# A change to a kernel

A Trainium2 kernel in raw Bass. Each change is traced through the code before it is run; then its result is given, and at the end why.

## The inputs

From the reference program:

~~~python
D_MODEL = 1024
BATCH = 1
SEQ = 256
DEPTH = 2
GRID_W = 64
CTX_LEN = 256
NORM_EPS = 1e-6
RW_HEAD_DIM = 64
RW_DIM = D_MODEL // 2
RW_HEADS = RW_DIM // RW_HEAD_DIM
RW_LORA_W = 32
RW_LORA_A = 32
RW_LORA_G = 96
RW_GN_EPS = 64e-5
RW_COLS = 3 * RW_DIM + 2 * RW_LORA_W + 2 * RW_LORA_A + RW_LORA_G
RW_SPLITS = (RW_DIM, 2 * RW_DIM, 3 * RW_DIM, 3 * RW_DIM + 2 * RW_LORA_W, 3 * RW_DIM + 2 * RW_LORA_W + 2 * RW_LORA_A)
MB_HEAD_DIM = 64
MB_DIM = D_MODEL // 2
MB_HEADS = MB_DIM // MB_HEAD_DIM
MB_GROUPS = 2
MB_STATE = 128
MB_CONV = 5
MB_CHUNK = 128
MB_XBC = MB_DIM + 2 * MB_GROUPS * MB_STATE
MB_COLS = MB_DIM + MB_XBC + 2 * MB_HEADS
MB_SPLITS = (MB_DIM, MB_DIM + MB_XBC)
MIX_IN = RW_COLS + MB_COLS
MIX_OUT = RW_DIM + MB_DIM
NA_HEAD_DIM = 64
NA_HEADS = D_MODEL // NA_HEAD_DIM
NA_KH = 8
NA_KW = 16
NA_QB = 16
NA_KB = 32
D_FF = 2816
N_EXPERTS = 8
TOP_K = 2
CONV_WIDTH = 3
D_CONV = 512
N_DIFF_HEADS = 4
DIFF_QK_DIM = 64
DIFF_V_DIM = 128
N_FOURIER_GROUPS = 8
def setup_inputs(seed=0):
    out = dict(first_inputs(seed))
    for name, value in second_inputs(seed + 1).items():
        if name != "x":
            out[name + "_2"] = value
    return out
def setup_inputs(seed=0):
    import zlib
    import numpy as np
    out = dict(_drawn_inputs(seed))
    spreads = {}
    factors = {'rw_w_up': 5.039,
     'rw_k_k': 2.896,
     'rw_k_a': 2.956,
     'rw_gn_w': 5.097,
     'rw_gn_b': 19.76,
     'mb_conv_b': 4.258,
     'mb_d': 4.603,
     'mb_norm_w': 2.811,
     'na_rpb': 27.257,
     'moe_router_b': 17.977,
     'ctx_2': 3.707,
     'ada_b_2': 5.807,
     'lambda_qk_2': 8.0,
     'subln_g_2': 8.0}
    for name, (base, spread) in spreads.items():
        noise = np.random.default_rng([zlib.crc32(name.encode()), seed]).standard_normal(out[name].shape)
        drawn = base * np.exp(spread * noise) if base else spread * noise
        out[name] = jnp.asarray(drawn.astype(out[name].dtype))
    for name, factor in factors.items():
        out[name] = (out[name] * factor).astype(out[name].dtype)
    return out
~~~

## The kernel

This version passes the check below. Parts that the changes do not touch are left out, as marked.

~~~python
import math
from contextlib import ExitStack
import numpy as np
import concourse.bass as bass
from concourse import mybir
F32 = mybir.dt.float32
ALU = mybir.AluOpType
ACT = mybir.ActivationFunctionType
AX = mybir.AxisListType
P = 128
D = 1024
KT = D // P
TC = 256
TL = 256
T = TC + TL
NCH = T // P
CTX, LAT = slice(0, TC), slice(TC, T)
# ... lines 18 to 29 left out
NE = 8
# ... lines 31 to 34 left out
CAP, GROUPS_OF = 96, 3
EXTRA = 5
MRING, MCOLS, PART = 14, 1408, 352
DOWN = [(p, c) for p in range(2) for c in range(PART // 32)]
# ... lines 39 to 43 left out
ADA = 24
# ... lines 45 to 69 left out
CONSTS = [("ident", 128), ("mean", 128), ("head", 128), ("upper", 128), ("upper_in", 128),
# ... lines 71 to 73 left out
          ("first", 64), ("ones", 128), ("count", 128), ("heads", 128), ("one", 64)]
# ... lines 75 to 82 left out
def constants():
# ... lines 84 to 90 left out
    c["one"] = np.broadcast_to(np.arange(64) == 31, (P, 64))
# ... lines 92 to 130 left out
def plan_slots(w):
    slots, first = [], {}
    def add(name, source, k0, kt, cols):
        first[name] = len(slots)
        for n0, width in cols:
            src = source[k0:k0 + kt * P, n0:n0 + width].rearrange("(k p) n -> p k n", p=P)
            slots.append((kt, width, src))
    def by(start, n, width=256):
        return [(start + n0, min(width, n - n0)) for n0 in range(0, n, width)]
# ... lines 140 to 166 left out
class Counts:
# ... lines 168 to 171 left out
    def did(self, engine, *names):
        self.count[engine] = self.count.get(engine, 0) + 1
        for name in names:
            assert (engine, name) not in self.values, (engine, name)
            self.values[engine, name] = self.count[engine]
        return 1
    def at(self, engine, name):
        return 1 if self.known is None else self.known[engine, name]
    def now(self, engine):
        return self.count[engine]
# ... lines 182 to 186 left out
def build(nc, w, out, counts, stop="end"):
    did, at, now = counts.did, counts.at, counts.now
    PE, AC, VE = "tensor", "scalar", "vector"
    PEM, ACM, VEM = "tensor, experts", "scalar, experts", "vector, experts"
    slots, first = plan_slots(w)
    with ExitStack() as ctx:
# ... lines 193 to 197 left out
        def cut(t, start, *dims):
            n = int(np.prod(dims))
            ap = t[:, start:start + n]
            if len(dims) == 2:
                ap = ap.rearrange("p (a b) -> p a b", a=dims[0])
            if len(dims) == 3:
                ap = ap.rearrange("p (a b c) -> p a b c", a=dims[0], b=dims[1])
            if len(dims) == 4:
                ap = ap.rearrange("p (a b c d) -> p a b c d", a=dims[0], b=dims[1], c=dims[2])
            return ap
# ... lines 208 to 216 left out
        arena = sb("arena", 15872)
        bank = [ctx.enter_context(nc.psum_tensor(f"bank{b}", [P, 512], F32))[:, :] for b in range(8)]
# ... lines 219 to 232 left out
        pe_done, act_done, vec_done = sem("pe_done"), sem("act_done"), sem("vec_done")
        pe_moe, ac_moe, ve_moe = sem("pe_moe"), sem("ac_moe"), sem("ve_moe")
# ... lines 235 to 238 left out
        block_info = ctx.enter_context(nc.sbuf_tensor("block_info", [1, 16], mybir.dt.int32))[:, :]
# ... lines 240 to 248 left out
        ADA_COLS = 2048
# ... lines 250 to 304 left out
        bm = [take(m, 4, P) for m in ("w0", "v", "ring 1")]
        zt = take("v", 4, P)
        POWER_BANK, GROW_BANK = (7, 2), (3, 4)
        def half_of(t, i, p, half):
            return cut(t[i][:, p, :], 256 * half, 2, P)
        xs, us = take("mix", 2, P), take("mix", 2, P)
        stt_ = take("mix", 2, P)
        state = take("mix", 8, P)
        G = cut(arena, 0, FT, T)
        sg = [tmpA, tmpB]
        chunk = [cut(arena, FT * T + 1024 * i, 4, 256) for i in range(CHUNKS)]
        sums = [cut(mix_t, 512 * ((i + 4) % SUMS), 2, 256) for i in range(SUMS)]
        later_rows = arena[:, 15360:15872]
        ROWS_BANK, TURNED_BANK = 6, 7
        q1 = cut(arena, 0, KT, TL)
        k1 = cut(mix_t, 0, KT, T)
        v1 = cut(arena, 2048, NCH, D)
        rb = cut(arena, 6144, 16, 6 * GRID_W)
        prt = [arena[:, 12288 + T * i:12288 + T * i + T] for i in range(7)] + [tmpA]
        pr = [prt[0:2], prt[2:4]]
        pt = [[cut(t, 0, NCH, P) for t in prt[i:i + 2]] for i in (4, 6)]
# ... lines 326 to 332 stand in the diff
        pm, pgw = cut(arena, 6720, 2, CAP), cut(arena, 6912, GROUPS_OF, 2, P)
        sgm = [cut(arena, 7680 + PART * i, PART) for i in range(2)]
        atok = cut(arena, 8384, 2, D)
        m_slots = [ring_t[:, MCOLS * i:MCOLS * i + MCOLS] for i in range(12)]
        m_slots += [arena[:, 13056 + MCOLS * i:13056 + MCOLS * i + MCOLS] for i in range(2)]
        UP_BANKS = ((0, 1, 2, 3, 4, 5), (6, 7, 0, 1, 2, 3))
        Y_BANKS = (6, 7, 5)
        lg, gates, ge, rank, chosen = (cut(small, 16 * i, 2, NE) for i in range(5))
        cmp_, cm2 = cut(small, 80, 2, NE, NE), cut(small, 208, 2, NE, NE)
        mx, sm = small[:, 336:338], small[:, 338:340]
        place = cut(small, 340, 2, NE)
        over, order = small[:, 356:372], small[:, 372:388]
        posb, gateb = cut(small, 388, 2, 14), cut(small, 416, 2, 14)
        which, w_pick, info = cut(small, 444, EXTRA, 16), cut(small, 524, EXTRA, 16), small[:, 604:620]
        place_past = cut(small, 620, 2, 2, NE)
        gb = cut(arena, 0, 4, TL)
        gc = cut(arena, 1024, 4, TL)
        vp = cut(arena, 2048, 4, TL + 2)
        q2, k2 = cut(arena, 3080, 4, TL), cut(arena, 4104, 4, T)
        v2 = cut(arena, 6152, NCH, 512)
        p2 = cut(arena, 8200, 2, 2, T)
# ... lines 354 to 368 left out
        CENTRED = {st: hT if st == 13 else aT for st in (5, 6, 7, 8, 9, 10, 11, 12, 13)}
# ... lines 370 to 373 left out
        def _(sy):
# ... lines 375 to 381 left out
            def ada_pair_in(u):
# ... lines 383 to 386 left out
                k, n0 = 2 * (u % 4), ADA_COLS * (1 + u // 4)
                sy.dma_start(ada_pair, ada_src[:, k:k + 2, n0:n0 + ADA_COLS]).then_inc(ada_more, 16)
# ... lines 389 to 395 left out
            def chunk_in(i):
# ... lines 397 to 400 left out
                src = w[("w_ada", "ada_w_2")[b]][layer].rearrange("(k p) n -> p k n", p=P)
                n0 = 256 * (n % ADA)
                sy.dma_start(chunk[i % CHUNKS], src[:, 4 * half:4 * half + 4, n0:n0 + 256]
# ... lines 404 to 412 left out
            while s < len(slots):
# ... lines 414 to 443 left out
                    chunks_in += 1
                while (0 < chunks_in < 2 * len(GROUP_OF) and
                       GROUP_OF[(chunks_in - CHUNKS) // 2] - 1 <= tile_of(s - RING)):
                    chunk_in(chunks_in)
                    chunks_in += 1
                if s == first["qkv"] + RING:
                    sy.wait_ge(pe_done, at(PE, ("ffn out", KT - 1)))
                    sy.wait_ge(vec_done, at(VE, ("chunk", 2 * len(GROUP_OF) - 1)))
                    sy.dma_start(rb.rearrange("p h n -> p (h n)"), w["bias"]).then_inc(bias_in, 16)
                if s == first["moe"]:
                    for old in range(s - RING, s):
                        sy.wait_ge(pe_done, at(PE, ("slot", old)))
                    per = at(PEM, ("per", "moe"))
                    def taken(i):
                        return ("up", i // 16, i % 16 // 2) if i < 32 else ("down", i - 32)
                    def block_in(e, expert):
                        one = bass.ds(expert, 1)
                        for i in range(ITEMS):
                            prev = i - MRING if i >= MRING else i + MRING * (uses(i) - 1)
                            sy.wait_ge(pe_moe, e * per + (at(PEM, taken(prev)) - (per if i < MRING else 0)))
# ... lines 464 to 478 stand in the diff
                    sy.wait_ge(vec_done, at(VE, "blocks"))
                    blocks = sy.value_load(block_info[0:1, 13:14], min_val=NE, max_val=NE + EXTRA)
                    with sy.Fori(NE - 1, blocks) as e:
                        expert = sy.value_load(block_info[0:1, bass.ds(e, 1)], min_val=0,
                                               max_val=NE - 1)
                        block_in(e, expert)
                    sy.wait_ge(pe_moe, blocks * per + per)
                load(s)
                if s == first["qkv"] + 11:
                    sy.wait_ge(vec_done, at(VE, ("norm", 2, KT - 1)))
                    sy.dma_start(hT[:, :, CTX], w["ctx2T"].rearrange("(k p) n -> p k n", p=P)
                                 ).then_inc(ctx2_in, 16)
                s += 1
            sy.wait_ge(act_done, at(AC, ("norm", 12, KT - 1, 1)))
            sy.dma_start(out.rearrange("(k p) n -> p k n", p=P), hT[:, :, LAT]).then_inc(stored, 16)
            sy.wait_ge(stored, 16)
        @block.tensor
        def _(pe):
            mm = nc.tensor.matmul
            def full(s):
# ... lines 499 to 537 left out
            def ada_tiles(k, ws, first_k, last_k):
                for t in range(4):
                    i = mm(bank[7][32 * t:32 * t + 2, :], csil[:, 0, k, :], ws[:, 512 * t:512 * t + 512],
                           start=first_k, stop=last_k, skip_group_check=True)
                return i
            def ada_turned(r):
                pe.wait_ge(act_done, at(AC, ("ada rows", r)))
                pick = ident[0:98, :].rearrange("p (t c) -> p t c", c=32)[:, :, 0:2]
                for q in range(4):
                    i = mm(bank[6][:, 8 * q:8 * q + 8], ada_rows[:, q * P:q * P + P], pick,
                           start=True, stop=True, skip_group_check=True)
# ... lines 549 to 566 left out
            for half in range(2):
                s = first["zg"] + half
                ws = full(s)
                for c in range(NCH):
                    for k in range(KT):
                        if half == 0 and c == 0:
                            normed(0, k)
                        i = mm(bank[2 + c][:, half * 256:half * 256 + 256], aT[:, k, c * P:c * P + P],
                               ws[:, k, :], start=(k == 0), stop=(k == KT - 1),
                               skip_group_check=True)
# ... lines 577 to 579 left out
            for c in range(NCH):
                for k in range(KT):
                    i = mm(bank[6][:, 16 * c:16 * c + 16], aT[:, k, c * P:c * P + P], ws[:, k, :],
                           start=(k == 0), stop=(k == KT - 1), skip_group_check=True)
# ... lines 584 to 586 left out
            def turned(name, src, b, sources=4):
                for m in range(sources):
                    i = nc.tensor.transpose(bank[b][:, m * P:m * P + P], src(m), ident)
                i.then_inc(pe_done, did(PE, name))
            def rkv_tile(n):
                s, m = first["rkv"] + n // 2, 96 if RKV[n] == 13 else P
                ws = full(s)
                for k in range(KT):
                    i = mm(bank[RKV_BANK[n]][0:m, :], ws[:, k, n % 2 * P:n % 2 * P + m], aT[:, k, :],
                           start=(k == 0), stop=(k == KT - 1), skip_group_check=True)
# ... lines 597 to 606 left out
            for g in range(2):
                for c in range(NCH):
                    cs_ = slice(c * P, c * P + P)
                    i = mm(bank[g][:, c * P:c * P + P], xb[:, 4 + g, cs_], xb[:, 6 + g, cs_],
                           start=True, stop=True, skip_group_check=True)
# ... lines 612 to 614 left out
            for c in range(NCH):
                for d in range(2):
                    i = mm(bank[6][:, 16 * c + 8 * d:16 * c + 8 * d + 8],
                           const("upper_in" if d == 0 else "lower_in"), a_tok[:, c, d, :],
                           start=True, stop=True, skip_group_check=True)
            i.then_inc(pe_done, did(PE, "cs"))
            u = 0
            for d in range(2):
                for step in range(NCH):
# ... lines 624 to 630 left out
                    for h in range(8):
                        i = mm(bank[h // 4][:, (h % 4) * P:(h % 4) * P + P],
                               a_tok[:, c, d, h:h + 1].broadcast_to([P, P]),
                               const("upper_in" if d == 0 else "lower_in"),
                               start=True, stop=True, skip_group_check=True)
# ... lines 636 to 641 left out
                    if u == 6:
                        pe.wait_ge(vec_done, at(VE, ("mods", 1)))
                        pe.wait_ge(act_done, at(AC, ("kk sq", 3)))
                        for j in range(4):
                            i = mm(bank[6][32 * j:32 * j + 32, :], const("head")[:, 48:80], kk_sq[j],
                                   start=True, stop=True, skip_group_check=True)
# ... lines 648 to 650 left out
                    if step:
                        for g in range(2):
                            i = mm(bank[3][:, 256 * g:256 * g + 256], xb[:, 6 + g, cs_],
                                   st_m[:, 256 * g:256 * g + 256], start=True, stop=True,
                                   skip_group_check=True)
                        i.then_inc(pe_done, did(PE, ("y off", u)))
                    pe.wait_ge(vec_done, at(VE, ("mt", u)))
                    for h in range(8):
                        i = mm(bank[2][:, h * HD:h * HD + HD], mt[:, h, :],
                               xdt[:, c, h * HD:h * HD + HD], start=True, stop=True,
                               skip_group_check=True)
                    i.then_inc(pe_done, did(PE, ("y diag", u)))
                    pe.wait_ge(vec_done, at(VE, ("xd2", u)))
                    for g in range(2):
                        i = mm(bank[4][:, 256 * g:256 * g + 256], bt[:, c, g * P:g * P + P],
                               xd2[:, 256 * g:256 * g + 256], start=True, stop=True,
                               skip_group_check=True)
# ... lines 668 to 740 left out
            def grams(u):
                pe.wait_ge(act_done, at(AC, ("bkt", u)))
                for jj in range(2):
                    for banks, src in (((6, 1), bh), ((0, 5), kh)):
                        for q in range(2):
                            hp = slice(64 * q, 64 * q + 64)
                            i = mm(bank[banks[q]][:, 256 * jj:256 * jj + 256], src[hp, jj, :],
                                   ar[u % 2][hp, jj, :], start=True, stop=True, skip_group_check=True)
                i.then_inc(pe_done, did(PE, ("grams", u)))
            def grams_a(u):
                pe.wait_ge(vec_done, at(VE, ("bb", u, 1)))
                for jj in range(2):
                    for q in range(2):
                        hp = slice(64 * q, 64 * q + 64)
                        i = mm(bank[(6, 1)[q]][:, P * jj:P * jj + P], ar[u % 2][hp, jj, 0:P],
                               bh[hp, jj, :], start=True, stop=True, skip_group_check=True)
                i.then_inc(pe_done, did(PE, ("A", u)))
            def two(b, o, lhs, rhs):
                for m in range(2):
                    i = mm(bank[b][:, o + P * m:o + P * m + P], lhs[:, m, :], rhs[:, m, :],
                           start=True, stop=True, skip_group_check=True)
# ... lines 762 to 795 left out
            for u, (d, c, pg) in enumerate(UNITS):
# ... lines 797 to 824 left out
                for jj in range(2):
                    mm(bank[0][:, P * jj:P * jj + P], ar[u % 2][:, jj, 0:P],
                       sin_[u % 2][:, jj, :], start=True, stop=False,
                       skip_group_check=True)
                    for q in range(2):
                        h = 4 * pg + 2 * jj + q
                        i = mm(bank[0][:, P * jj + HD * q:P * jj + HD * q + HD],
                               kb[u % 2][:, 2 * q + jj, 0:P],
                               vt[:, c, h * HD:h * HD + HD],
                               start=False, stop=True, skip_group_check=True)
# ... lines 835 to 847 left out
                for jj in range(2):
                    mm(bank[5][:, P * jj:P * jj + P], ar[u % 2][:, jj, P:2 * P],
                       sin_[u % 2][:, jj, :], start=(jj == 0), stop=False, skip_group_check=True)
                    for q in range(2):
                        h = 4 * pg + 2 * jj + q
                        mm(bank[5][:, P * jj + HD * q:P * jj + HD * q + HD],
                           kb[u % 2][:, 2 * q + jj, P:2 * P], vt[:, c, h * HD:h * HD + HD],
                           start=False, stop=False, skip_group_check=True)
# ... lines 856 to 858 left out
                for jj in range(2):
                    for q in range(2):
                        i = mm(bank[0][:, P * jj + HD * q:P * jj + HD * q + HD],
                               half_of(TD, 0, q, 1)[:, jj, :], xs[:, jj, HD * q:HD * q + HD],
                               start=True, stop=True, skip_group_check=True)
# ... lines 864 to 867 left out
                for jj in range(2):
                    j = 2 * pg + jj
                    mm(bank[6][:, P * jj:P * jj + P], bkt[u % 2][:, jj, :], us[:, jj, :],
                       start=True, stop=False, skip_group_check=True)
                    i = mm(bank[6][:, P * jj:P * jj + P], bkt[u % 2][:, 2 + jj, :],
                           vt[:, c, j * P:j * P + P], start=False, stop=True,
                           skip_group_check=True)
                i.then_inc(pe_done, did(PE, ("s", u)))
                for jj in range(2):
                    for q in range(2):
                        i = mm(bank[5][:, P * jj + HD * q:P * jj + HD * q + HD],
                               bb[u % 2][:, 2 * q + jj, P:2 * P], us[:, jj, HD * q:HD * q + HD],
                               start=False, stop=True, skip_group_check=True)
                i.then_inc(pe_done, did(PE, ("y", u)))
            def mix_part(j, ks):
                sl = first["mix_out"] + j // 2
                ws = full(sl)
                for k in ks:
                    src = mix[:, k, :] if k < 4 else ym_t[:, k - 4, :]
                    if j == 0 and k < 4:
                        pe.wait_ge(vec_done, at(VE, "o_rw" if k == 3 else ("o_rw", k)))
                    i = mm(bank[MIX_BANKS[j % 5]], ws[:, k, j % 2 * P:j % 2 * P + P], src,
                           start=(k == 4), stop=(k == 3), skip_group_check=True)
# ... lines 891 to 907 left out
            def sum_up(g):
                for q in QUADS_OF[g]:
# ... lines 910 to 912 left out
                    for t in range(4):
                        n = 4 * q + t
                        pe.wait_ge(vec_done, at(VE, ("chunk", 2 * n + 1)))
                        i = mm(bank[ROWS_BANK][32 * t:32 * t + 32, :], const("one", 64)[:, 31 - m:63 - m],
                               sums[n % SUMS].rearrange("p s n -> p (s n)"), start=(m == 0), stop=(m == 5),
                               skip_group_check=True)
# ... lines 919 to 996 left out
            def values(u):
# ... lines 998 to 1000 left out
                for q in range(2):
                    pe.wait_ge(act_done, at(AC, ("pt1", u, q)))
                    hd, o = 2 * j + q, 128 * (u % 2) + 64 * q
                    for m in range(NCH):
                        i = mm(bank[6][:, o:o + HD], pt[u % 2][q][:, m, :], v1[:, m, hd * HD:hd * HD + HD],
                               start=(m == 0), stop=(m == NCH - 1), skip_group_check=True)
# ... lines 1007 to 1043 left out
            for c in range(2):
                for k in range(KT):
                    if c == 0:
                        normed(3, k)
                    i = mm(bank[1][:, 8 * c:8 * c + 8], aT[:, k, TC + c * P:TC + c * P + P],
                           ws[:, k, :], start=(k == 0), stop=(k == KT - 1), skip_group_check=True)
            i.then_inc(pe_done, did(PE, "router"))
            for n in range(4):
                c, f0 = n // 2, 4 * (n % 2)
                for m in range(4):
                    i = nc.tensor.transpose(bank[2 + n][:, m * P:m * P + P],
                                            aT[:, f0 + m, TC + c * P:TC + c * P + P], ident)
                i.then_inc(pe_done, did(PE, ("atok", n)))
            pe.wait_ge(vec_done, at(VE, "chosen"))
            mm(bank[6][:, 0:8], const("upper"), chosen[:, 0, :], start=True, stop=True,
               skip_group_check=True)
            mm(bank[6][:, 8:16], const("upper"), chosen[:, 1, :], start=True, stop=False,
               skip_group_check=True)
            mm(bank[6][:, 8:16], const("ones"), chosen[:, 0, :], start=False, stop=True,
               skip_group_check=True)
            for c in range(2):
                i = mm(bank[6][:, 16:24], const("ones"), chosen[:, c, :], start=(c == 0),
                       stop=(c == 1), skip_group_check=True)
# ... lines 1067 to 1077 stand in the diff
                    for g in range(GROUPS_OF):
                        for q in range(4):
                            tq = slice(32 * q, 32 * q + 32)
                            i = mm(bank[q][:, 256 * half:256 * half + 256], yp[tq, g, P * half:P * half + P],
                                   pgt[tq, g, :], start=(g == 0), stop=(g == GROUPS_OF - 1),
                                   skip_group_check=True)
                return i
            pe.wait_ge(vec_done, at(VE, "P first"))
            pe.wait_ge(act_done, at(AC, ("atok", 3)))
            gather().then_inc(pe_done, did(PE, "gather first"))
            def expert_block(e, mark):
                def of_act(name):
                    pe.wait_ge(ac_moe, e * aper + at(ACM, name))
                def of_act_last(name):
# ... lines 1092 to 1097 stand in the diff
                for p in range(2):
                    for k in range(KT):
# ... lines 1100 to 1106 stand in the diff
                                of_vec(("hid", 0, g - 1))
# ... lines 1108 to 1114 stand in the diff
                                i.then_inc(pe_moe, mark(PEM, ("gu", p, g), *([("up", p, k)] if g == 2 else [])))
                        if k < KT - 1:
                            i.then_inc(pe_moe, mark(PEM, ("up", p, k)))
                for n, (p, c) in enumerate(DOWN):
                    ws = landed(32 + n)
                    for g in range(GROUPS_OF):
                        if n == 0 and g == 0:
                            of_vec(("gT", 0, 2))
                            of_vec(("hid", 1, 0))
                        if c == 0 and p == 1:
                            of_vec(("gT", 1, g))
                        for q in range(4):
                            i = mm(bank[Y_BANKS[g]][32 * q:32 * q + 32, 0:256],
                                   gT[:, p, g, 32 * c:32 * c + 32],
                                   ws[:, 256 * q:256 * q + 256], start=(n == 0),
                                   stop=(n == len(DOWN) - 1), skip_group_check=True)
                    i.then_inc(pe_moe, mark(PEM, ("down", n)))
                    if n == 7:
                        of_vec(("hid", 1, 2))
                        of_act_last(("y", 2))
                        outputs_back().then_inc(pe_moe, mark(PEM, "back"))
                    if n == 14:
                        of_vec(("h", KT - 1))
                        of_vec("Pg")
                        for g in range(GROUPS_OF):
                            for c in range(2):
                                i = nc.tensor.transpose(bank[1 + g // 2][:, 256 * (g % 2) + c * P:
                                                                         256 * (g % 2) + c * P + P],
                                                        pgw[:, g, c, :], ident)
                        i.then_inc(pe_moe, mark(PEM, "gates turned"))
                    if n == 16:
                        of_vec("P")
                        gather().then_inc(pe_moe, mark(PEM, "gather"))
            def marked(engine, *names):
                return 1
            for e in range(NE - 1):
                expert_block(e, marked)
            pe.wait_ge(vec_done, at(VE, "blocks"))
            blocks = pe.value_load(block_info[0:1, 13:14], min_val=NE, max_val=NE + EXTRA)
            with pe.Fori(NE - 1, blocks) as e:
                expert_block(e, did)
            counts.values[PEM, ("per", "moe")] = counts.count[PEM] - per
            pe.wait_ge(ac_moe, blocks * aper + aper)
            outputs_back().then_inc(pe_done, did(PE, "back last"))
            squares_in(4, LAT)
            mean_after(5, 4)
            squares_in(5, LAT)
            product("in2", first["in2"], 8, aT, LAT, [2, 3],
                    lambda j: pe.wait_ge(act_done, at(AC, ("in2", j))), of=5)
            pe.wait_ge(act_done, at(AC, ("in2", 15)))
            pe.wait_ge(act_done, at(AC, ("norm", 13, KT - 1, 0)))
            def turn(n):
                src = q2[:, n, :] if n < 4 else k2[:, n - 4, LAT]
                if n >= 2:
                    pe.wait_ge(vec_done, at(VE, ("rope", n - 2)))
                if n >= 4:
                    pe.wait_ge(act_done, at(AC, ("k2", n - 4)))
                mm(bank[6 + n % 2][:, 0:TL], const("turn"), src, start=True, stop=True
                   ).then_inc(pe_done, did(PE, ("turn", n)))
            for half in range(2):
                s = first["in2"] + 8 + half
                ws = full(s)
                for t in range(2):
                    j = 2 * half + t
                    if j >= 2:
                        pe.wait_ge(act_done, at(AC, ("k2", j - 2)))
                    for k in range(KT):
# ... lines 1182 to 1215 left out
            def values2(w_):
# ... lines 1217 to 1221 left out
                for m in range(NCH):
                    i = mm(bank[6 + w_ % 2][:, o:o + P], pt2[:, w_ % 2, m, :], v2[:, m, hd * P:hd * P + P],
                           start=(m == 0), stop=(m == NCH - 1), skip_group_check=True)
# ... lines 1225 to 1273 left out
            for c in range(2):
                for g in range(0, KT, 2):
                    if n >= 2:
                        pe.wait_ge(act_done, at(AC, ("fab", n - 2)))
                    for m in range(2):
                        if c == 0:
                            normed(9, g + m)
                        i = mm(bank[2 + n % 2][:, 256 * m:256 * m + 256],
                               aT[:, g + m, TC + c * P:TC + c * P + P], const("cs128", 256),
                               start=True, stop=True, skip_group_check=True)
# ... lines 1284 to 1299 left out
        def _(ac):
            act = nc.scalar.activation
            def square(st, sl, k):
                src = CENTRED[st] if st in CENTRED else hT
                act(SQUARES[st][:, k, sl], src[:, k, sl], ACT.Square
# ... lines 1305 to 1324 left out
            def apply(st, sl):
                for k in range(KT):
                    ac.wait_ge(vec_done, at(VE, ("norm", st, k)))
                    for s in range(2):
# ... lines 1329 to 1339 left out
                        src = hT if st == 13 else aT
                        act(dst[:, k, SEQS[s]], src[:, k, SEQS[s]], ACT.Identity, bias=bias,
                            scale=scale).then_inc(act_done, did(AC, ("norm", st, k, s)))
            def copy(name, dst, src, scale=1.0):
                act(dst, src, ACT.Copy, scale=scale).then_inc(act_done, did(AC, name))
# ... lines 1345 to 1368 left out
            ac.wait_ge(act_done, now(AC))
            act(flat, flat, ACT.Exp, scale=-1.0).then_inc(act_done, did(AC, "exp abs"))
            ac.wait_ge(act_done, now(AC))
            act(flat, flat, ACT.Ln, bias=1.0).then_inc(act_done, did(AC, "ln"))
            act(a_neg, row("mb_a_log", 16), ACT.Exp).then_inc(act_done, did(AC, "a_neg"))
            def own(n):
                ac.wait_ge(pe_done, at(PE, ("rkv", n)))
                j = RKV[n]
                if j == 13:
                    act(llg[0:96, :], bank[RKV_BANK[n]][0:96, :], ACT.Copy, scale=mu0g[0:96, :]
                        ).then_inc(act_done, did(AC, ("own", n)))
                else:
                    dst = llw if j == 12 else (r_, k_, v_)[j // 4][:, j % 4, :]
                    act(dst, bank[RKV_BANK[n]], ACT.Copy, scale=mu0[:, j:j + 1]
# ... lines 1383 to 1429 left out
            for j in range(4):
                ac.wait_ge(pe_done, at(PE, ("ym turned", j)))
                act(ym_t[:, j, :], bank[LATE_BANKS[0][j]], ACT.Copy, scale=col("mb_norm_w", j)
# ... lines 1433 to 1536 left out
            weights(0)
            for u in range(len(NA_UNITS)):
                if u + 1 < len(NA_UNITS):
                    weights(u + 1)
                for q in range(2):
                    ac.wait_ge(pe_done, at(PE, ("pt1", u, q)))
                    copy(("pt1", u, q), pt[u % 2][q], cut(bank[4 + q], 0, NCH, P))
            for k in range(KT):
                ac.wait_ge(vec_done, at(VE, ("centre", 13, k)))
                square(13, CTX, k)
            for k in range(KT):
                if k == 4:
                    root(13, CTX)
                ac.wait_ge(vec_done, at(VE, ("na res", k)))
                square(3, LAT, k)
            norm(3, LAT)
            ac.wait_ge(vec_done, at(VE, "lg max"))
            act(small[:, 32:48], small[:, 32:48], ACT.Exp).then_inc(act_done, did(AC, "ge"))
            for n in range(4):
                ac.wait_ge(pe_done, at(PE, ("atok", n)))
                copy(("atok", n), atok[:, n // 2, 512 * (n % 2):512 * (n % 2) + 512], bank[2 + n])
# ... lines 1558 to 1569 stand in the diff
            act(small[:, 700:701], small[:, 604:605], ACT.Copy).then_inc(ac_moe, per)
            blocks = ac.value_load(block_info[0:1, 13:14], min_val=NE, max_val=NE + EXTRA)
            with ac.Fori(0, blocks) as e:
                def of_pe(name):
                    ac.wait_ge(pe_moe, e * pper + at(PEM, name))
                for p in range(2):
                    for g in range(GROUPS_OF):
                        n = GROUPS_OF * p + g
                        of_pe(("gu", p, g))
                        if n >= 2:
                            ac.wait_ge(ve_moe, e * vper + at(VEM, ("hid", (n - 2) // 3, (n - 2) % 3)))
                        act(sgm[n % 2], bank[UP_BANKS[p][2 * g]][:, 0:PART], ACT.Silu
                            ).then_inc(ac_moe, did(ACM, ("sg", p, g)))
# ... lines 1583 to 1590 stand in the diff
            counts.values[ACM, ("per", "moe")] = counts.count[ACM] - per
            squares_after(4, LAT, "moe res")
            norm(4, LAT)
            centred_squares(5, LAT)
            norm(5, LAT)
            for j in range(16):
                ac.wait_ge(pe_done, at(PE, ("in2", j)))
                src = bank[2 + j % 2][:, 0:TL]
                if j < 8:
                    copy(("in2", j), (gb if j < 4 else gc)[:, j % 4, :], src)
                elif j < 12:
                    copy(("in2", j), vp[:, j - 8, 1:TL + 1], src)
                else:
                    copy(("in2", j), q2[:, j - 12, :], src, HD ** -0.5)
            for j in range(4):
                ac.wait_ge(pe_done, at(PE, ("k2", j)))
                copy(("k2", j), k2[:, j, :], bank[2 + j % 2])
            for n in range(8):
                ac.wait_ge(pe_done, at(PE, ("v2", n)))
                copy(("v2", n), v2[:, n % 4, 256 * (n // 4):256 * (n // 4) + 256],
                     bank[4 + n % 2][:, 0:256])
# ... lines 1612 to 1657 left out
        def _(ve):
# ... lines 1659 to 1673 left out
            def scaled(st, sl):
# ... lines 1675 to 1677 left out
                ve.wait_ge(vec_done, now(VE))
                src = CENTRED[st] if st in CENTRED else hT
                dst = hT if st == 13 else aT
                for k in range(KT):
                    V.tensor_tensor(dst[:, k, sl], src[:, k, sl], tmpA[:, 0:n], ALU.mult
# ... lines 1683 to 1688 left out
            def op(name, ins):
                ins.then_inc(vec_done, did(VE, name))
                ve.wait_ge(vec_done, now(VE))
            def residual(name, j, src, gate, seqs):
                for s in seqs:
                    part = src[:, SEQS[s]] if len(seqs) == 2 else src
# ... lines 1695 to 1707 left out
            def scales(stages):
                ve.wait_ge(vec_done, now(VE))
# ... lines 1710 to 1721 left out
            def products_by_partition(ns):
                for n in ns:
                    b = LATER[n // ADA][0]
                    for k in range(KT):
# ... lines 1726 to 1728 left out
                        for s in range(2 if k else 0):
# ... lines 1730 to 1732 left out
                            else:
                                ve.wait_ge(vec_done, now(VE) - 1)
# ... lines 1735 to 1737 left out
            def columns_out(g):
# ... lines 1739 to 1743 left out
                for c in range(4):
                    s_, half = c // 2, c % 2
                    src = cut(bank[TURNED_BANK], c * P, 4, 32)[:, :, 0:6].rearrange("p t m -> p m t")
# ... lines 1747 to 1750 left out
                    V.tensor_tensor(dst, src, add.rearrange("p (m t) -> p m t", t=4), ALU.add
# ... lines 1752 to 1813 left out
            ve.wait_ge(vec_done, now(VE))
            u = 0
            for d in range(2):
# ... lines 1817 to 1820 left out
                for step in range(NCH):
# ... lines 1822 to 1826 left out
                    ve.wait_ge(vec_done, now(VE))
# ... lines 1828 to 2008 left out
            for u, (d, c, pg) in enumerate(UNITS):
# ... lines 2010 to 2053 left out
                ve.wait_ge(vec_done, now(VE))
# ... lines 2055 to 2100 left out
            def maxima(u):
# ... lines 2102 to 2108 left out
                ve.wait_ge(vec_done, now(VE))
# ... lines 2110 to 2162 left out
            op("top 2", V.tensor_tensor(gates, chosen, ge, ALU.mult))
            op("gate sum", V.tensor_reduce(sm, gates, AX.X, ALU.add))
            op("gate 1/sum", V.reciprocal(mx, sm))
            op("gates", V.tensor_tensor(gates, gates, wide(mx[:, :, None], 2, NE), ALU.mult))
# ... lines 2167 to 2171 left out
            op("gateb", V.tensor_copy(gateb[:, :, 0:NE], gates))
            for c in range(2):
                V.tensor_scalar(pm[:, c, :], const("count", CAP), posb[:, c, 0:1], None, ALU.is_equal
# ... lines 2175 to 2177 left out
            for i in range(2):
                op(("over", i), V.tensor_scalar(over[:, NE * i:NE * i + NE], bank[6][:, 16:24],
                                                CAP * (i + 1) + 0.5, None, ALU.is_gt))
            for i in range(2):
                op(("order part", i), V.tensor_tensor(cmp_[:, i], cut(const("first", 64), 0, NE, NE),
                                                      wide(over[:, None, NE * i:NE * i + NE], NE, NE), ALU.mult))
# ... lines 2184 to 2189 left out
                                                        ALU.is_equal, ALU.mult))
            op("posb rest", V.memset(posb[:, :, NE:14], -1.0))
            op("gateb rest", V.memset(gateb[:, :, NE:14], 0.0))
            for i in range(2):
                op(("past", i), V.tensor_scalar(place_past[:, :, i, :], place, -float(CAP * (i + 1)), None, ALU.add))
            which4 = which.rearrange("p i (m e) -> p i m e", m=2)
            pick4 = w_pick.rearrange("p i (m e) -> p i m e", m=2)
            for c in range(2):
                op(("posb", c, 0), V.tensor_tensor(
                    w_pick, which, wide(place_past[:, c].rearrange("p m e -> p (m e)")[:, None, :], EXTRA, 16),
                    ALU.mult))
                op(("posb", c), V.tensor_reduce(posb[:, c, NE:NE + EXTRA], w_pick, AX.X, ALU.add))
                op(("gateb", c, 0), V.tensor_tensor(
                    pick4, which4, wide(gates[:, c, :][:, None, None, :], EXTRA, 2, NE), ALU.mult))
                op(("gateb", c), V.tensor_reduce(gateb[:, c, NE:NE + EXTRA], w_pick, AX.X, ALU.add))
            op("info 0", V.tensor_copy(info[:, 0:14], const("count", 14)))
            op("expert 0", V.tensor_tensor(pick4, which4, wide(const("count", 8)[:, None, None, :], EXTRA, 2, NE),
                                           ALU.mult))
            op("expert", V.tensor_reduce(info[:, NE:NE + EXTRA], w_pick, AX.X, ALU.add))
            op("over sum", V.tensor_reduce(info[:, 13:14], over, AX.X, ALU.add))
            op("blocks 0", V.tensor_scalar(info[:, 13:14], info[:, 13:14], float(NE), None, ALU.add))
# ... lines 2211 to 2217 stand in the diff
            def back_added(f, inc, counter, name):
                V.scalar_tensor_tensor(hT[:, f, LAT], bank[f // 2][:, 256 * (f % 2):256 * (f % 2) + 256],
                                       mod(0, 1, 5, f, 1), hT[:, f, LAT], ALU.mult, ALU.add
                                       ).then_inc(inc, did(counter, (name, f)))
            with ve.Fori(0, blocks) as e:
                def of_pe(name):
                    ve.wait_ge(pe_moe, e * pper + at(PEM, name))
                def of_pe_last(name):
                    ve.wait_ge(pe_moe, e * pper + (at(PEM, name) - pper))
                def hidden_turned(p, g):
                    ve.wait_ge(ve_moe, e * per + at(VEM, ("hid", p, g)))
                    V.transpose(gT[:, p, g, :], hid[:, p, g, :]).then_inc(ve_moe, did(VEM, ("gT", p, g)))
                of_pe_last("gather")
                for c in range(2):
                    V.tensor_scalar(pm[:, c, :], const("count", CAP), posb[:, c, bass.ds(e + 1, 1)], None,
                                    ALU.is_equal).then_inc(ve_moe, did(VEM, "P" if c else "P 0"))
                of_pe_last("gates turned")
                for g in range(GROUPS_OF):
                    slots_ = const("count", CAP)[:, 32 * g:32 * g + 32]
                    for c in range(2):
                        V.tensor_scalar(cut(pgw[:, g, c, :], 0, 4, 32), wide(slots_[:, None, :], 4, 32),
                                        posb[:, c, bass.ds(e, 1)], gateb[:, c, bass.ds(e, 1)], ALU.is_equal,
                                        ALU.mult).then_inc(ve_moe, did(VEM, "Pg" if g * c == 2 else ("Pg", g, c)))
                for p in range(2):
                    for g in range(GROUPS_OF):
                        of_pe(("gu", p, g))
                        ve.wait_ge(ac_moe, e * aper + at(ACM, ("sg", p, g)))
                        V.tensor_tensor(hid[:, p, g, :], sgm[(GROUPS_OF * p + g) % 2],
                                        bank[UP_BANKS[p][2 * g + 1]][:, 0:PART], ALU.mult
                                        ).then_inc(ve_moe, did(VEM, ("hid", p, g)))
                        if g:
                            hidden_turned(p, g - 1)
                    hidden_turned(p, GROUPS_OF - 1)
# ... lines 2251 to 2256 stand in the diff
            for f in range(KT):
                back_added(f, vec_done, VE, "moe res")
            ve.wait_ge(vec_done, now(VE))
            norm(4, LAT)
            norm(5, LAT)
            V.memset(vp[:, :, 0:1], 0.0).then_inc(vec_done, did(VE, "vp edge 0"))
            V.memset(vp[:, :, TL + 1:TL + 2], 0.0).then_inc(vec_done, did(VE, "vp edge 1"))
            lq = cut(row("lambda_qk_2", 256), 0, 2, 2, 64)
            op("lam products", V.tensor_tensor(lprod[:, 0:2, :], lq[:, :, 0, :], lq[:, :, 1, :], ALU.mult))
            op("lam sums", V.tensor_reduce(lamv[:, 0:2], lprod[:, 0:2, :], AX.X, ALU.add))
            ve.wait_ge(act_done, at(AC, ("in2", 11)))
            op("gc v", V.tensor_tensor(vp[:, :, 1:TL + 1], vp[:, :, 1:TL + 1], gc, ALU.mult))
            for j in range(4):
                dst = mix[:, j, LAT]
                op(("conv2", j, 0), V.tensor_scalar(dst, vp[:, j, 0:TL], col("conv_w_2", j), None, ALU.mult))
                for tap in (1, 2):
                    op(("conv2", j, tap), V.scalar_tensor_tensor(dst, vp[:, j, tap:tap + TL],
                                                                 col("conv_w_2", 4 * tap + j), dst,
                                                                 ALU.mult, ALU.add))
                V.tensor_tensor(dst, dst, gb[:, j, :], ALU.mult
                                ).then_inc(vec_done, did(VE, "o_conv" if j == 3 else ("o_conv", j)))
            for n in range(8):
                src = q2[:, n, :] if n < 4 else k2[:, n - 4, LAT]
# ... lines 2280 to 2282 left out
                op(("rope cos", n), V.tensor_tensor(src, src, const("cos", 256), ALU.mult))
                op(("rope", n), V.tensor_tensor(src, src, rt[:, n % 2, :], ALU.add))
# ... lines 2285 to 2318 left out
            def add_scaled(name, j, src, gate):
                op((name, j, "gated"), V.tensor_scalar(tmpA[:, 0:TL], src, mod(*gate, j, 1), None, ALU.mult))
# ... lines 2321 to 2327 left out
            def mlp(i, st):
                norm(st, LAT)
                for j in range(F2T):
# ... lines 2331 to 2334 left out
                    ve.wait_ge(vec_done, now(VE))
# ... lines 2336 to 2346 left out
INPUTS = ("w_ada", "ada_w_2", "mix_w_in", "mix_w_out", "rw_w_up", "rw_a_up", "rw_g_up",
          "ffn_w1", "ffn_w3", "ffn_w2", "na_w_qkv", "na_w_out", "moe_router_w",
          "moe_w1", "moe_w3", "moe_w2", "w_in_2", "w_out_mix_2", "w_out_fourier_2",
# ... lines 2350 to 2396 left out
~~~

## The check

Each version is built for the chip and then run in the instruction-level simulator with its race detector on. The run must end, and the outputs must be finite and agree with the reference within bounds. A version can fail by a data race, a semaphore race, a deadlock, NaN or inf, wrong values, a read of memory that it has not written, or a refusal by the build. The simulator fills memory that was never written with NaN and refuses most reads of bytes that still belong to an earlier tile.

## Change 1, to the kernel above

~~~diff
--- before.py
+++ after.py
@@ -326,7 +326,7 @@
         negmax, esum, rsum = (cut(small, 32 * i, 16, 2) for i in range(3))
         otok, o1 = cut(a_t, 0, 2, D), cut(a_t, 2048, KT, TL)
         NA_UNITS = [(j, qt) for j in range(KT) for qt in range(2)]
-        ac_ = cut(arena, 0, KT, CAP)
+        ac_ = cut(arena, 0, GROUPS_OF, 256)
         hid = cut(arena, 768, 2, GROUPS_OF, PART)
         gT = cut(arena, 2880, 2, GROUPS_OF, PART)
         yp, pgt = cut(arena, 5184, GROUPS_OF, 256), cut(arena, 5952, GROUPS_OF, 256)
@@ -464,15 +464,13 @@
                             dst = m_slots[i % MRING]
                             if i < 32:
                                 k, n0 = i % 16 // 2, MCOLS * (i // 16)
-                                src = w["moe_w3" if i % 2 else "moe_w1"][0]
-                                src = src[one, k * P:k * P + P, n0:n0 + MCOLS]
+                                src = w["moe_w3" if i % 2 else "moe_w1"][0][one, :, n0:n0 + MCOLS]
+                                src = src.rearrange("e (t r) n -> (e t) r n", t=4)[:, 32 * k:32 * k + 32, :]
                             else:
                                 p, c = DOWN[i - 32]
                                 src = w["moe_w2"][0][one, MCOLS * p:MCOLS * p + MCOLS, :]
                                 src = src.rearrange("e (t r) n -> (e t) r n", t=4)[:, 32 * c:32 * c + 32, :]
                                 dst = dst[:, 0:D]
-                            if i < 32:
-                                src = src.rearrange("e p n -> p (e n)")
                             sy.dma_start(dst, src).then_inc(m_full[i % MRING], 16)
                     with sy.Fori(0, NE - 1) as e:
                         block_in(e, e)
@@ -1067,11 +1065,12 @@
             i.then_inc(pe_done, did(PE, "places"))
             vper, aper = at(VEM, ("per", "moe")), at(ACM, ("per", "moe"))
             def gather():
-                for f in range(KT):
+                for g in range(GROUPS_OF):
                     for c in range(2):
-                        i = mm(bank[0 if f >= 4 else 4][:, (f % 4) * CAP:(f % 4) * CAP + CAP],
-                               atok[:, c, f * P:f * P + P], pm[:, c, :], start=(c == 0), stop=(c == 1),
-                               skip_group_check=True)
+                        for q in range(4):
+                            i = mm(bank[4 * (g // 2)][32 * q:32 * q + 32, 256 * (g % 2):256 * (g % 2) + 256],
+                                   pm[:, c, 32 * g:32 * g + 32], atok[:, c, 256 * q:256 * q + 256],
+                                   start=(c == 0), stop=(c == 1), skip_group_check=True)
                 return i
             def outputs_back():
                 for half in range(2):
@@ -1092,6 +1091,8 @@
                     pe.wait_ge(ac_moe, e * aper + (at(ACM, name) - aper))
                 def of_vec(name):
                     pe.wait_ge(ve_moe, e * vper + at(VEM, name))
+                def of_vec_last(name):
+                    pe.wait_ge(ve_moe, e * vper + (at(VEM, name) - vper))
                 def landed(i):
                     pe.wait_ge(m_full[i % MRING], e * (16 * uses(i)) + 16 * (i // MRING + 1))
                     return m_slots[i % MRING]
@@ -1100,7 +1101,7 @@
                         ws = [landed(16 * p + 2 * k + i) for i in range(2)]
                         for g in range(GROUPS_OF):
                             if k == 0 and p == 0 and g == 0:
-                                of_act_last("gathered")
+                                of_vec_last(("gathered", GROUPS_OF - 1))
                             if k == 0 and p == 0 and g == 2:
                                 of_act_last(("y", 2))
                             if k == 0 and p == 1 and g:
@@ -1108,7 +1109,7 @@
                             for i_ in range(2):
                                 b = bank[UP_BANKS[p][2 * g + i_]]
                                 for t in range(4):
-                                    i = mm(b[32 * t:32 * t + 32, 0:PART], ac_[:, k, 32 * g:32 * g + 32],
+                                    i = mm(b[32 * t:32 * t + 32, 0:PART], ac_[:, g, 32 * k:32 * k + 32],
                                            ws[i_][:, PART * t:PART * t + PART], start=(k == 0),
                                            stop=(k == KT - 1), skip_group_check=True)
                             if k == KT - 1:
@@ -1558,12 +1559,6 @@
             apply(13, CTX)
             per = at(ACM, ("per", "moe"))
             pper, vper = at(PEM, ("per", "moe")), at(VEM, ("per", "moe"))
-            def gathered(name, inc, counter):
-                for h in range(2):
-                    act(ac_[:, 4 * h:4 * h + 4, :], cut(bank[4 - 4 * h], 0, 4, CAP), ACT.Copy
-                        ).then_inc(inc, did(counter, name if h else (name, 0)))
-            ac.wait_ge(pe_done, at(PE, "gather first"))
-            gathered("gathered first", act_done, AC)
             ac.wait_ge(act_done, now(AC))
             ac.wait_ge(vec_done, at(VE, "blocks"))
             counts.count[ACM] = per
@@ -1583,8 +1578,6 @@
                 of_pe("gates turned")
                 act(pgt[:, 0:2, :], cut(bank[1], 0, 2, 256), ACT.Copy).then_inc(ac_moe, did(ACM, "gates 0"))
                 act(pgt[:, 2, :], bank[2][:, 0:256], ACT.Copy).then_inc(ac_moe, did(ACM, "gates"))
-                of_pe("gather")
-                gathered("gathered", ac_moe, ACM)
                 of_pe(("down", len(DOWN) - 1))
                 for g in range(GROUPS_OF):
                     act(yp[:, g, :], bank[Y_BANKS[g]][:, 0:256], ACT.Copy).then_inc(ac_moe, did(ACM, ("y", g)))
@@ -2211,7 +2204,13 @@
             op("blocks", V.tensor_copy(block_info[0:1, 0:14], info[0:1, 0:14]))
             per = at(VEM, ("per", "moe"))
             pper, aper = at(PEM, ("per", "moe")), at(ACM, ("per", "moe"))
+            def gathered(g, inc, counter, name):
+                V.transpose(ac_[:, g, :], bank[4 * (g // 2)][:, 256 * (g % 2):256 * (g % 2) + 256]
+                            ).then_inc(inc, did(counter, (name, g)))
             ve.wait_ge(pe_done, at(PE, "gather first"))
+            for g in range(GROUPS_OF):
+                gathered(g, vec_done, VE, "gathered first")
+            ve.wait_ge(vec_done, now(VE))
             counts.count[VEM] = per
             V.memset(small[:, 701:702], 0.0).then_inc(ve_moe, per)
             blocks = ve.value_load(block_info[0:1, 13:14], min_val=NE, max_val=NE + EXTRA)
@@ -2251,6 +2250,9 @@
                 of_pe("back")
                 for f in range(KT):
                     back_added(f, ve_moe, VEM, "h")
+                of_pe("gather")
+                for g in range(GROUPS_OF):
+                    gathered(g, ve_moe, VEM, "gathered")
                 ve.wait_ge(ve_moe, e * per + now(VEM))
             counts.values[VEM, ("per", "moe")] = counts.count[VEM] - per
             ve.wait_ge(pe_done, at(PE, "back last"))
~~~

### Trace

1. Hunks in order.
 - `ac_`: from `cut(arena, 0, KT, CAP)` to `cut(arena, 0, GROUPS_OF, 256)`; 8·96 = 768 columns against 3·256 = 768.
 - `block_in`: the up weights now come as `(e t) r n` rows `32k:32k+32`; ring slots `m_slots`, semaphore `m_full`.
 - `gather`: slots as output rows, banks 4 (g = 0, 1) and 0 (g = 2).
 - New `of_vec_last`.
 - `expert_block`: `of_act_last("gathered")` becomes `of_vec_last(("gathered", GROUPS_OF - 1))`.
 - Up matmul: lhsT is `ac_[:, g, 32 * k:32 * k + 32]`.
 - ACT: `gathered` and its two uses leave (before the loop and in it); `aper` falls by 2.
 - VE: `gathered` by `V.transpose`, three before the loop and three at the end of each trip; `vper` rises by 3.

2. Space. `hid` starts at arena column 768 and `ac_` ends at 0 + 768. No overlap.

3. Does the feature order agree? `gather` with q puts, at partition 32q+s and column 256(g%2)+j, slot 32g+s of feature 256q+j. The Vector transpose works in independent 32×32 blocks, as the Trainium skill states in its VectorE page. So `ac_[32q+i, g, 32b+s]` holds feature 256q+32b+i of slot 32g+s. The up matmul with k takes columns 32k..32k+31, hence partition 32q+i is feature 256q+32k+i. The weights: 1024 rows split with t=4 give r=256, and rows 32k..32k+31 of each t land on partition 32t+r', feature 256t+32k+r'. For k=0, k=3 (96..127) and k=7 (224..255) the two sides agree, and all 1024 features are met once. Output rows 32t are still slots of group g. Values agree.

4. Is the DMA well formed? The source is [4, 32, 1408] and the destination [128, 1408]; the `moe_w2` path already has [4, 32, 1024] into [128, 1024]. The e dimension has size 1, so `(e t)` is one stride of 256·2816. The old reshape for i < 32 is removed with the old slice. Closed.

5. Accumulation in `gather`. For each g, c=0 starts on four quadrants, then c=1 adds. Groups 0 and 1 share bank 4, but group 0 has finished before group 1's start clears bits, and the clear leaves data alone. Each output is 32 rows by 256 columns, starting at partition 0/32/64/96. Closed.

6. Is the new transpose legal? VectorE reads fp32 from PSUM and writes SBUF `[128, 256]`, both multiples of 32. Only one PSUM input is present. The skill gives no ban on a PSUM source. Closed as far as the text goes.

7. First trip, e=0. VE waits `pe_done` for `"gather first"`, transposes three groups, then `ve.wait_ge(vec_done, now(VE))`, then the `memset` adds `per` to `ve_moe`. PE waits for `at(VEM, ("gathered", 2)) - vper`, which is at most `vper` because counting began at `per`. So the first up matmul follows the transposes. ACT's reads of banks 2..5 for `atok` precede `gather first` through `act_done` `("atok", 3)`. Closed.

8. Middle trip, bank 0 and 4 before `gather` at n=16. Bank 0: `back_added` reads it, and PE took `of_vec(("h", KT - 1))` at n=14. Bank 4: Silu of g=2 precedes `hid (0,2)`, which precedes `("gT", 0, 2)`, awaited at n=0. VE then takes `of_pe("gather")`. Both closed. `ac_` is rewritten only after `gather`, which follows all up matmuls of the trip in PE order. Closed.

9. The removed wait: what else did it cover? In ACT's body the order was: `of_pe("gates turned")`, read `bank[1]` into `pgt[:, 0:2]`, read `bank[2]` into `pgt[:, 2]`, then `of_pe("gather")` and `gathered`. ACT is a strict FIFO queue, so `of_act_last("gathered")` at the head of the next trip also held PE until those two reads were over. Now PE waits on VE only. Next trip, p=0, k=0: g=0 writes `UP_BANKS[0][0:2]` = banks 0 and 1; g=1 writes banks 2 and 3; only g=2 waits `of_act_last(("y", 2))`.

10. Does another path order ACT's reads of banks 1 and 2 before those writes? VE's `gathered` is after `of_pe("back")`, `back_added` and `of_pe("gather")`. VE's only waits on `ac_moe` in the loop are for `("sg", p, g)`, earlier in ACT's queue than the `gates` copies. PE after n=14 waits on `of_vec("P")` and on `landed`. The weight DMAs wait on `pe_moe` alone, in `block_in`. PE's `of_act_last(("y", 2))` at n=7 concerns the previous trip. No path exists. ACT may still sit before `act(pgt[:, 0:2, :], cut(bank[1], ...))` of trip e when PE starts bank 1 in trip e+1. Between them stand the rest of the down matmuls (n=15..21), so in time ACT will usually be done, yet no semaphore says so. The PSUM page has an engine read and a TensorE write of one bank and quadrant at the same time as a collision. This is an unordered read and write, met at the head of trip e=1.

11. Is there a second case after the loop? PE takes `pe.wait_ge(ac_moe, blocks * aper + aper)` and runs `outputs_back()`, which writes banks 0..3. Formerly ACT's `gathered` read of bank 0 was covered by that count. Now VE's last `gathered` for g=2 reads `bank[0][:, 0:256]`, and PE has no wait on `ve_moe` here. ACT's last `y` copies wait on `("down", 21)`, not on VE. So bank 0 is also unordered between VE's read and PE's write.

12. Other uses. `pgt` is rewritten by ACT after `gates turned`; PE's `outputs_back` at n=7 has already read the old one and precedes it in PE order. `yp` and `pgt` for the next `back` are guarded by `("y", 2)` at n=7. Semaphore counts `aper` and `vper` are drawn from `counts`, so removed and added increments balance. No cycle: VE's `gathered` needs PE n=16, which needs `P` and `h`, both earlier in VE's queue. Closed.

13. Weighing. Layout, DMA, legality and counts hold. Two orders were lost with ACT's `gathered`: bank 1 and 2 (ACT's `gates` reads against the next trip's up matmuls) and bank 0 after the loop (VE's read against `back last`). The first is met earlier, on every trip from e=1, and lacks ordering on every schedule even if timing hides a wrong value. The forecast is that the race detector reports a PSUM data race, most likely on bank 1.

Verdict before the run: it fails with a data race (chance of passing: 10 in 100).

### Result

The version failed with a data race.

~~~text
PsumBankConflict: PSUM bank conflict (core 0): PE WRITE(bank1) and the earlier Activation READ(bank1) both use PSUM bank 1, partitions 0-31, and nothing orders them: the earlier instruction is Activation instruction #802 and engine PE is only synchronized with Activation instructions through #801.
Prior Instruction I-16513 : ACT Activation wait:S[pe_moe]>=R[Activation_tmp_16510] out=[dt.float32@arena_set+5952:[[15872, 128], [1, 512]]] in=[dt.float32@bank1_set:[[512, 128], [1, 512]], 0, 1, 0] func=ActivationFunctionType.Copy  update:S[ac_moe]++1
Current Instruction I-7352 :  PE Matmult out=[dt.float32@bank1_set:[[512, 32], [1, 352]]] in=[dt.float32@ring_set+1408:[[16896, 128], [1, 352]], dt.float32@arena_set:[[15872, 128], [1, 32]]] start_tensor_calc=True stop_tensor_calc=False tile_size=(128, 32) tile_position=(0, 0) 
~~~

## Trying a fix

Steps 9 and 10 found this fault: PE's first `bank1` up matmul (I-7352, 352 columns) meets ACT's `gates 0` read (I-16513, Activation #802), while PE knows Activation only through #801. This repair adds a wait on `gates`, plus step 11's missing `ve_moe` wait.

~~~diff
--- before.py
+++ after.py
@@ -1103,4 +1103,5 @@
                             if k == 0 and p == 0 and g == 0:
                                 of_vec_last(("gathered", GROUPS_OF - 1))
+                                of_act_last("gates")
                             if k == 0 and p == 0 and g == 2:
                                 of_act_last(("y", 2))
@@ -1157,4 +1158,5 @@
             counts.values[PEM, ("per", "moe")] = counts.count[PEM] - per
             pe.wait_ge(ac_moe, blocks * aper + aper)
+            pe.wait_ge(ve_moe, blocks * vper + vper)
             outputs_back().then_inc(pe_done, did(PE, "back last"))
             squares_in(4, LAT)
~~~

`gates` follows `gates 0` in ACT's queue, so one wait covers both bank reads; at e=0 its target lies below the initial `aper`. VE contributes `vper` before the loop and `vper` per trip, so the final target is met exactly. Neither wait closes a cycle, since both producers need only PE work already issued. The remaining risk is a later fault hidden by this one, such as the PSUM source of the transpose or numerical agreement. Chance of passing: 85 in 100.

The patched version passed the check.

The run confirms both added waits together, with the transpose from PSUM and the values; neither wait was run alone, and the patched version was not run on a chip. It cures the fault and keeps the change whole. Both waits cover slightly more than the hazards: PE's first up matmul also waits for the bank 2 copy, which only g=1 needs, and the last `outputs_back()` also waits for VE's bank 4 transpose.

## Why change 1 failed

Before the change, `of_act_last("gathered")` protected these lines: ACT's `gathered` stood behind both `pgt` copies in its queue. The deciding rule is the message's: one bank, shared partitions, nothing ordering the accesses. The PSUM page says that a TensorE write at the same time as a ScalarE or VectorE read raises `PSUM_COLLISION` and spoils the read, so a chip would be harmed whenever they overlap.

The trace in hindsight. The forecast was right. Steps 9 and 10 decided it by asking what else the removed wait covered. Steps 1, 5 and 11 swap the banks: `4 * (g // 2)` is 0 for g = 0 and 1 and 4 for g = 2, so groups 0 and 1 share bank 0, and VE's g = 2 transpose reads `bank[4][:, 0:256]`. Their conclusions stand, since the transposes of groups 0 and 1 read bank 0. Recounted: `DOWN` has 22 entries, so n=15..21 do follow the transposes of the gates; `aper` falls by 2 and `vper` rises by 3. Step 6 rested only on the absence of a ban; the patched version keeps the transposes from PSUM, so the build and simulator accept them, which settles nothing about the chip. Step 11's second fault, bank 0 at `"back last"`, stands in the failing code; the patched version lacks it through its wait on `ve_moe`. Whether it would be reported alone was not run. The pass also bears out steps 3 and 4 and the conclusion of step 5.

To carry over. When work moves to another engine and the wait on it is replaced, list every earlier read and write on the old engine's queue that the old wait also covered, and do the same for the count waited for after the loop. Each of them that conflicts with a later access, in PSUM by bank and quadrant, must still be ordered before it by some path; add a wait only where no path is left.
